# A change to a kernel

A Trainium2 kernel in Tile for eight cores. Each change is traced through the code before it is run; then its result is given, and at the end why.

## The inputs

From the reference program:

~~~python
D_MODEL = 1024
BATCH = 1
SEQ = 2048
DEPTH = 1
HEAD_DIM = 64
A_Q_HEADS = 8
A_KV_HEADS = 2
A_WINDOW = 128
B_GROUPS = ((128, 1), (512, 4), (2048, 16))
B_HEADS_PER_GROUP = 8
A_WIDTH = A_Q_HEADS * HEAD_DIM
B_WIDTH = B_HEADS_PER_GROUP * HEAD_DIM
N_BRANCHES = 2
N_BUCKETS = 32
MAX_DISTANCE = 1024
REL_HEADS = A_Q_HEADS + len(B_GROUPS) * B_HEADS_PER_GROUP
PROJ_SIZES = (A_WIDTH, A_KV_HEADS * HEAD_DIM, A_KV_HEADS * HEAD_DIM,
              len(B_GROUPS) * B_WIDTH, len(B_GROUPS) * B_WIDTH, len(B_GROUPS) * B_WIDTH,
              A_WIDTH, B_WIDTH, N_BRANCHES * D_MODEL)
IN_WIDTH = sum(PROJ_SIZES)
EPS = 1e-6
NEG_INF = -1e30
kernel_name = "hybrid_gated_window_dilated_attention_block"
_drawn_inputs = setup_float32
def setup_float32(seed: int = 0) -> dict:
    key = jax.random.key(0)
    ks = jax.random.split(key, 16)
    f32 = jnp.float32
    x = jax.random.normal(ks[0], (BATCH, SEQ, D_MODEL), f32)
    norm_gain = 1.0 + 0.02 * jax.random.normal(ks[1], (DEPTH, D_MODEL), f32)
    w_in = jax.random.normal(ks[2], (DEPTH, D_MODEL, IN_WIDTH), f32) * D_MODEL ** -0.5
    q_norm_a = 1.0 + 0.02 * jax.random.normal(ks[3], (DEPTH, HEAD_DIM), f32)
    k_norm_a = 1.0 + 0.02 * jax.random.normal(ks[4], (DEPTH, HEAD_DIM), f32)
    q_norm_b = 1.0 + 0.02 * jax.random.normal(ks[5], (DEPTH, HEAD_DIM), f32)
    k_norm_b = 1.0 + 0.02 * jax.random.normal(ks[6], (DEPTH, HEAD_DIM), f32)
    sink_a = 0.5 * jax.random.normal(ks[7], (DEPTH, A_Q_HEADS), f32)
    rel_bias = 0.5 * jax.random.normal(ks[8], (N_BUCKETS, REL_HEADS), f32)
    w_branch_a = jax.random.normal(ks[9], (DEPTH, A_WIDTH, D_MODEL), f32) * A_WIDTH ** -0.5
    w_branch_b = jax.random.normal(ks[10], (DEPTH, B_WIDTH, D_MODEL), f32) * B_WIDTH ** -0.5
    b_merge = 0.1 * jax.random.normal(ks[11], (DEPTH, N_BRANCHES, D_MODEL), f32)
    w_out = jax.random.normal(ks[12], (DEPTH, D_MODEL, D_MODEL), f32) * D_MODEL ** -0.5
    return {"x": x, "norm_gain": norm_gain, "w_in": w_in, "q_norm_a": q_norm_a,
            "k_norm_a": k_norm_a, "q_norm_b": q_norm_b, "k_norm_b": k_norm_b,
            "sink_a": sink_a, "rel_bias": rel_bias, "w_branch_a": w_branch_a,
            "w_branch_b": w_branch_b, "b_merge": b_merge, "w_out": w_out}
def setup_float32(seed=0):
    import zlib
    import numpy as np
    out = dict(_drawn_inputs(seed))
    spreads = {}
    factors = {'norm_gain': 8.0,
     'q_norm_a': 8.0,
     'k_norm_a': 8.0,
     'q_norm_b': 8.0,
     'k_norm_b': 8.0,
     'sink_a': 8.0,
     'rel_bias': 3.027,
     'b_merge': 8.0}
    for name, (base, spread) in spreads.items():
        noise = np.random.default_rng([zlib.crc32(name.encode()), seed]).standard_normal(out[name].shape)
        drawn = base * np.exp(spread * noise) if base else spread * noise
        out[name] = jnp.asarray(drawn.astype(out[name].dtype))
    for name, factor in factors.items():
        out[name] = (out[name] * factor).astype(out[name].dtype)
    return out
def setup_inputs():
    return {k: jnp.asarray(v).astype(jnp.bfloat16) for k, v in setup_float32(0).items()}
~~~

## The kernel

This version passes the check below.

~~~python
import math
import ml_dtypes
import numpy as np
import concourse.bass as bass
from concourse import mybir
from concourse.dve_ops import TENSOR_TENSOR_REDUCE, TENSOR_TENSOR_REDUCE_ADD_MIN
from concourse.libnrt import PhysicalAddress, get_dma_mask_from_physical
from concourse.masks import make_identity
from concourse.replica_groups import logical_to_physical_core_id
F32 = mybir.dt.float32
BF = mybir.dt.bfloat16
FH = mybir.dt.float16
AF = mybir.ActivationFunctionType
OP = mybir.AluOpType
AX = mybir.AxisListType
PSUM = bass.MemoryType.PSUM
DRAM = bass.MemoryType.DRAM
S = 2048
D = 1024
NT = 16
KD = 8
EPS = 1e-6
NEG = -1e30
ALL = [list(range(8))]
DIL = (1, 1, 4, 16)
HALF = (128, 64, 64, 64)
def input_shard_spec():
    return {"sink_a": (None, ("core_a", "core_b", "hbm"))}
def _bucket(rel):
    half = 16
    me = 8
    n = np.abs(rel)
    nf = np.maximum(n, me).astype(np.float32)
    large = me + (
        np.log(nf / np.float32(me)).astype(np.float32)
        / np.float32(math.log(1024 / me))
        * np.float32(half - me)
    ).astype(np.int32)
    large = np.minimum(large, half - 1)
    return (rel > 0).astype(np.int32) * half + np.where(n < me, n, large)
def _onehots():
    oh = np.zeros((33, 4, 512), np.float32)
    j = np.arange(512)
    rel = j - 255
    for g in range(4):
        ok = np.abs(rel) <= HALF[g]
        b = _bucket(rel * DIL[g])
        oh[b[ok], g, j[ok]] = 1.0
        oh[32, g, j[~ok]] = 1.0
    return oh.astype(ml_dtypes.bfloat16)
def kernel(tc, ins, outs):
    nc = tc.nc
    x = ins["x"]
    out = outs[0]
    w_in = ins["w_in"]
    pid = nc.partition_id()
    PE = nc.tensor
    oh_dram = nc.inline_tensor(_onehots(), name="bucket_onehot")
    from contextlib import ExitStack
    with ExitStack() as st:
        cst = st.enter_context(tc.tile_pool(name="cst", bufs=1))
        dram = st.enter_context(tc.tile_pool(name="dram", bufs=1, space=DRAM))
        wk = st.enter_context(tc.tile_pool(name="wk", bufs=2))
        pp = st.enter_context(tc.tile_pool(name="pp", bufs=2, space=PSUM))
        xn = cst.tile([128, 2, D], BF, name="xn", tag="wmg")
        po = nc.sync.snap(pid + 0)
        pa = nc.scalar.snap(pid + 0)
        for j, h, c in ((0, 0, 0), (0, 1, 3), (1, 0, 1), (1, 1, 2)):
            eng, o = (nc.scalar, pa) if h else (nc.sync, po)
            eng.dma_start(
                xn[64 * h : 64 * h + 64, j, :],
                x[0, c * 512 : (c + 1) * 512, :].rearrange("(s i) d -> i s d", i=64)[:, bass.ds(o, 1), :].rearrange(
                    "i s d -> i (s d)"))
        rows = cst.tile([32, 128], BF, name="rows")
        nc.vector.memset(rows[:], 0.0)
        nc.sync.dma_start(rows[0:8, :], ins["norm_gain"][0, :].rearrange("(k p) -> k p", p=128))
        wraw = cst.tile([128, KD, 896], BF, name="wraw", tag="w16a")
        kv = (pid >> 2) * 64
        hd = pid * 64
        def load_w(eng, slot, base, o, n):
            o = eng.snap(o)
            for g in range(n):
                eng.dma_start(
                    wraw[:, :, (slot + g) * 64 : (slot + g + 1) * 64],
                    w_in[0, :, base + 512 * g : base + 512 * g + 512][:, bass.ds(o, 64)].rearrange(
                        "(k p) c -> p k c", p=128),
                )
        load_w(nc.scalar, 0, 0, hd, 1)
        load_w(nc.scalar, 1, 768, hd, 3)
        load_w(nc.scalar, 4, 512, kv, 1)
        load_w(nc.scalar, 5, 2304, hd, 3)
        load_w(nc.scalar, 8, 640, kv, 1)
        load_w(nc.scalar, 9, 3840, hd, 3)
        load_w(nc.scalar, 12, 5376, hd, 2)
        rbh = cst.tile([33, 4], BF, name="rbh")
        nc.vector.memset(rbh[:], NEG)
        nc.sync.dma_start(
            rbh[0:32, :], ins["rel_bias"][:, :].rearrange("b (g h) -> b g h", h=8)[:, :, bass.ds(po, 1)].rearrange(
                "b g h -> b (g h)"))
        oh = cst.tile([33, 4, 512], BF, name="oh", tag="yT")
        nc.sync.dma_start(oh[:], oh_dram[:, :, :])
        hTo = cst.tile([128, 4, 64, KD], FH, name="hTo", tag="hTo")
        hT = cst.tile([128, 4, 8, 64 * KD], FH, name="hT", tag="big")
        xst = ExitStack()
        cc = xst.enter_context(tc.collective(replica_groups=ALL, shared_outs=[hT[:]], sems=4))
        order = ExitStack()
        order.enter_context(tc.manual_schedule(engines={mybir.EngineType.Pool}))
        idf = cst.tile([128, 128], F32, name="idf")
        make_identity(nc, idf[:])
        idb = cst.tile([128, 128], BF, name="idb")
        nc.vector.tensor_copy(idb[:], idf[:])
        idh = cst.tile([128, 128], FH, name="idh")
        eye = nc.vector.tensor_copy(idh[:], idf[:])
        mhalf = cst.tile([128, 8], F32, name="mhalf")
        nc.gpsimd.memset(mhalf[:], -0.5)
        zer = cst.tile([128, 512], BF, name="zer")
        nc.vector.memset(zer[:], 0.0)
        qz = [cst.tile([128, S], FH, name=f"qz{g}") for g in range(4)]
        for g in range(4):
            lo = 64 if g in (0, 2) else 0
            (nc.vector if g < 2 else nc.gpsimd).memset(qz[g][lo : lo + 64, :], 0.0)
        warm = cst.tile([128, 1], F32, name="warm")
        nc.scalar.activation(warm[:], idf[:, 0:1], AF.Tanh)
        def warm_up(n):
            for i in range(n):
                wps = pp.tile([128, 512], F32, name="wps", tag="pq")
                PE.matmul(wps[:], idb[:], zer[:], start=True, stop=True)
        warm_up(6)
        gain = cst.tile([128, KD], F32, name="gain")
        so = cst.tile([128, 2], F32, name="so")
        ro = cst.tile([128, 2], F32, name="ro")
        xop = []
        def put_rows(c):
            j, h = ((0, 0), (1, 0), (1, 1), (0, 1))[c]
            return nc.vector.tensor_tensor(
                hTo[:, c, :, :].rearrange("p i k -> p k i"), xop[j][:, :, 64 * h : 64 * h + 64],
                gain[:].unsqueeze(2).to_broadcast([128, KD, 64]), op=OP.mult)
        for j in range(2):
            junk = wk.tile([128, D], BF, name="junk", tag="ptS")
            with tc.issue_after(eye.ins):
                nc.vector.custom_op(
                    TENSOR_TENSOR_REDUCE, out=junk[:], in0=xn[:, j, :], in1=xn[:, j, :],
                    s0=EPS, s1=1.0 / D, accum_out=so[:, j : j + 1])
            nc.gpsimd.tensor_tensor(ro[:, j : j + 1], so[:, j : j + 1], mhalf[:, 0:1], op=OP.pow)
            xh = wk.tile([128, D], FH, name="xh", tag="ptS")
            nc.vector.tensor_scalar_mul(xh[:], xn[:, j, :], ro[:, j : j + 1])
            ps = pp.tile([128, KD, 128], FH, name="xop", tag="tr")
            if j == 0:
                gps = pp.tile([128, 32], BF, name="gps", tag="acc", bufs=1)
                PE.transpose(gps[:], rows[:], idb[0:32, 0:32])
                nc.vector.tensor_copy(gain[:], gps[:, 0:8])
            for k in range(KD):
                lastp = PE.transpose(ps[:, k, :], xh[:, k * 128 : (k + 1) * 128], idh[:])
            xop.append(ps)
            if j == 0:
                put_rows(0)
        for c in range(1, 4):
            last = put_rows(c)
        def send_rows(c):
            inc = cc.remote_dma_broadcast_einops(
                hT[:, c], hTo[:, c].rearrange("p i k -> p (i k)"), remote_sem=cc.sems[c], repeat="R p f -> S p R f")
            cc.wait_inc(cc.sems[c], inc, acquire=[hT[:, c]])
        send_rows(0)
        send_rows(1)
        late = ExitStack()
        late.enter_context(tc.issue_after(last.ins))
        late.enter_context(tc.issue_after(lastp.ins))
        hTv = hT[:].rearrange("p c r (i k) -> p (c r i) k", k=KD)
        rows2 = cst.tile([32, 128], BF, name="rows2")
        nc.vector.memset(rows2[:], 0.0)
        nc.sync.dma_start(rows2[8:24, :], ins["b_merge"][0].rearrange("g d -> (g d)").rearrange("(k p) -> k p", p=128))
        for col, nm in enumerate(("q_norm_a", "q_norm_b", "k_norm_a", "k_norm_b")):
            nc.sync.dma_start(
                rows2[24 + col : 25 + col, :].rearrange("p (h c) -> p h c", h=2),
                ins[nm][0:1, :].unsqueeze(1).to_broadcast([1, 2, 64]))
        sink_b = cst.tile([128, 1], BF, name="sink_b")
        nc.vector.memset(sink_b[:], 0.0)
        nc.sync.dma_start(sink_b[:], ins["sink_a"][0:1, 0:1].to_broadcast([128, 1]))
        cols = cst.tile([128, 32], F32, name="cols")
        bm = cst.tile([128, 16], F32, name="bm")
        hg = cst.tile([128, 2], F32, name="hg")
        sink = cst.tile([128, 1], F32, name="sink")
        def columns():
            bps = pp.tile([128, 32], BF, name="bps", tag="acc", bufs=1)
            PE.transpose(bps[:], rows2[:], idb[0:32, 0:32])
            nc.vector.tensor_copy(cols[:], bps[:])
            nc.vector.tensor_scalar_mul(bm[:], cols[:, 8:24], 0.5)
            nc.vector.scalar_tensor_tensor(hg[:], cols[:, 24:26], 0.125, cols[:, 26:28], op0=OP.mult, op1=OP.mult)
            nc.vector.tensor_copy(sink[:], sink_b[:])
        kT = cst.tile([128, 2, S], FH, name="kT", tag="kT")
        va = cst.tile([128, NT, 66], BF, name="va")
        vs1 = cst.tile([128, 17, 66], BF, name="vs1")
        vs4 = cst.tile([128, 4, 5, 66], BF, name="vs4")
        vs16 = cst.tile([128, 16, 66], BF, name="vs16")
        nc.gpsimd.memset(va[:, :, 64:65], 1.0)
        nc.gpsimd.memset(vs1[:, :, 64:65], 1.0)
        nc.gpsimd.memset(vs4[:, :, :, 64:65], 1.0)
        nc.gpsimd.memset(vs16[:, :, 64:65], 1.0)
        vd = dram.tile([2, S, 64], BF, name="vd")
        sgT = cst.tile([128, 2, 8, 128], BF, name="sgT")
        nd = [cst.tile([128, NT, 66], F32, name=f"nd{g}") for g in range(3)]
        comb = cst.tile([128, 2, NT, 66], F32, name="comb")
        nd.append(comb[:, 1])
        ndd = dram.tile([2, S, 66], F32, name="ndd")
        bias = [None] * 4
        def make_bias(g):
            bsk = dram.tile([128 * 512 + 512], BF, name=f"bsk{g}")
            lhs = wk.tile([33, 128], BF, name="rbrep")
            nc.vector.tensor_copy(lhs[:], rbh[:, g : g + 1].to_broadcast([33, 128]))
            pl = pp.tile([128, 512], F32, name="pl", tag="sc")
            PE.matmul(pl[:], lhs[:], oh[:, g, :], start=True, stop=True)
            lrep = wk.tile([128, 512], BF, name="lrep", tag="sb", bufs=4)
            nc.vector.tensor_copy(lrep[:], pl[:])
            nc.sync.dma_start(bsk[0 : 128 * 512].rearrange("(p j) -> p j", p=128), lrep[:])
            n = 384 if g == 0 else 256
            bt = cst.tile([128, n], BF, name=f"bias{g}")
            c0 = 255 - (128 if g == 0 else 64)
            src = bsk[c0 : c0 + 128 * 511].rearrange("(p j) -> p j", j=511)[:, 0:n]
            nc.sync.dma_start(bt[:], src)
            bias[g] = bt
        for g in range(4):
            make_bias(g)
        warm_up(6)
        late.close()
        qns = {}
        sgs = {}
        def proj_phases(t):
            pq = pp.tile([128, 512], F32, name="pq", tag="pq")
            for k in range(KD):
                lh = hTv[:, t * 128 : (t + 1) * 128, k]
                mm = PE.matmul(pq[:], lh, wraw[:, k, 0:512], start=(k == 0), stop=(k == KD - 1))
            sq = wk.tile([128, 512], F32, name="sq")
            nc.scalar.activation(sq[:], pq[:], AF.Square)
            s8 = wk.tile([128, 8], F32, name="s8")
            nc.vector.tensor_reduce(s8[:], sq[:].rearrange("p (h c) -> p h c", c=64), axis=AX.X, op=OP.add)
            nc.gpsimd.tensor_scalar(s8[:], s8[:], 1.0 / 64, EPS, op0=OP.mult, op1=OP.add)
            r8 = wk.tile([128, 8], F32, name="r8")
            nc.gpsimd.tensor_tensor(r8[:], s8[:], mhalf[:, 0:8], op=OP.pow)
            yield mm
            pv = pp.tile([128, 384], F32, name="pv", tag="pv", bufs=1)
            for k in range(KD):
                lh = hTv[:, t * 128 : (t + 1) * 128, k]
                PE.matmul(pv[:], lh, wraw[:, k, 512:896], start=(k == 0), stop=(k == KD - 1))
            vz = wk.tile([128, 6, 64], BF, name="vz", bufs=3)
            nc.scalar.activation(vz[:], pv[:].rearrange("p (h c) -> p h c", c=64), AF.Copy)
            th = wk.tile([128, 2, 64], F32, name="th")
            nc.scalar.activation(th[:], pv[:, 256:384].rearrange("p (h c) -> p h c", c=64), AF.Tanh, scale=0.5)
            qn = wk.tile([128, 512], FH, name="qn", bufs=4)
            nc.vector.tensor_tensor(
                qn[:].rearrange("p (h c) -> p h c", c=64), pq[:].rearrange("p (h c) -> p h c", c=64),
                r8[:].unsqueeze(2).to_broadcast([128, 8, 64]), op=OP.mult)
            qns[t] = qn
            sg = wk.tile([128, 2, 64], BF, name="sg", bufs=4)
            nc.vector.scalar_tensor_tensor(sg[:], th[:], 1.0, vz[:, 4:6, :], op0=OP.add, op1=OP.mult)
            sgs[t] = sg
            nc.gpsimd.tensor_copy(va[:, t, 0:64], vz[:, 0, :])
            nc.gpsimd.tensor_copy(vs1[(64 if t else 0) : (128 if t else 64), t, 0:64], vz[0:64, 1, :])
            nc.gpsimd.tensor_copy(vs1[0:64, t + 1, 0:64], vz[64:128, 1, :])
            nc.sync.dma_start(
                vd[:, t * 128 : (t + 1) * 128, :].rearrange("g p d -> p g d"), vz[:, 2:4, :])
            if t % 4 == 1:
                c = t // 4
                if c == 0:
                    nc.sync.dma_start(vs4[0:64, :, 0, 0:64], vd[0, 0:256, :].rearrange("(p r) d -> p r d", r=4))
                else:
                    s4 = 512 * c - 256
                    nc.sync.dma_start(
                        vs4[:, :, c, 0:64], vd[0, s4 : s4 + 512, :].rearrange("(p r) d -> p r d", r=4))
            if t == NT - 1:
                nc.sync.dma_start(vs4[0:64, :, 4, 0:64], vd[0, S - 256 : S, :].rearrange("(p r) d -> p r d", r=4))
                nc.sync.dma_start(vs16[:, :, 0:64], vd[1, :, :].rearrange("(p r) d -> p r d", r=16))
            yield
        def qk_pair(i):
            cs = slice(i * 256, (i + 1) * 256)
            ps = pp.tile([128, 4, 256], FH, name="qkp", tag="tr")
            for b in range(4):
                for j in range(2):
                    PE.transpose(ps[:, b, j * 128 : (j + 1) * 128], qns[2 * i + j][:, b * 128 : (b + 1) * 128], idh[:])
            nc.vector.tensor_copy(kT[:, :, cs], ps[:, 2:4, :])
            nc.scalar.activation(qz[0][0:64, cs], ps[0:64, 0, :], AF.Copy, scale=hg[0:64, 0:1])
            nc.vector.tensor_scalar_mul(qz[1][64:128, cs], ps[64:128, 0, :], hg[64:128, 1:2])
            nc.scalar.activation(qz[2][0:64, cs], ps[0:64, 1, :], AF.Copy, scale=hg[0:64, 1:2])
            nc.vector.tensor_scalar_mul(qz[3][64:128, cs], ps[64:128, 1, :], hg[64:128, 1:2])
            pst = pp.tile([128, 256], BF, name="sgp", tag="tr")
            for j in range(2):
                PE.transpose(pst[:, j * 128 : (j + 1) * 128], sgs[2 * i + j][:].rearrange("p h c -> p (h c)"), idb[:])
            nc.vector.tensor_scalar_mul(
                sgT[:, :, i], pst[:].rearrange("p (n j) -> p j n", j=2), 0.5)
        def a_tile(t):
            k0 = max(0, t - 1)
            k1 = min(NT, t + 2)
            blocks = [((kb - k0) * 128, 128, va[:, kb, 0:65]) for kb in range(k0, k1)]
            return (0, t, qz[0][:, t * 128 : (t + 1) * 128], kT[:, 0, k0 * 128 : k1 * 128],
                    (k1 - k0) * 128, (k0 - t + 1) * 128, blocks)
        def win_tile(g, col, q_ap, k_fn, ln, j, vblk):
            lo = max(0, 128 * j - 64)
            hi = min(ln, 128 * j + 192)
            o = 64 if j == 0 else 128
            blocks = [(0, o, vblk(j, o)), (o, hi - lo - o, vblk(j + 1, hi - lo - o))]
            return (g, col, q_ap, k_fn(lo, hi), hi - lo, lo - (128 * j - 64), blocks)
        def g1_tile(t):
            return win_tile(1, t, qz[1][:, t * 128 : (t + 1) * 128], lambda lo, hi: kT[:, 0, lo:hi], S, t,
                            lambda b, rows: vs1[0:rows, b, 0:65])
        def g4_tile(m):
            j, r = divmod(m, 4)
            k4 = kT[:, 1, :].rearrange("p (n r) -> p r n", r=4)
            q4 = qz[2][:].rearrange("p (n r) -> p r n", r=4)
            return win_tile(2, m, q4[:, r, 128 * j : 128 * (j + 1)], lambda lo, hi: k4[:, r, lo:hi], 512, j,
                            lambda b, rows: vs4[0:rows, r, b, 0:65])
        def g16_tile(r):
            k16 = kT[:, 1, :].rearrange("p (n r) -> p r n", r=16)
            q16 = qz[3][:].rearrange("p (n r) -> p r n", r=16)
            return (3, r, q16[:, r, :], k16[:, r, :], 128, 64, [(0, 128, vs16[:, r, 0:65])])
        def attend(tiles):
            for phase in attend_phases(tiles):
                pass
        def attend_phases(tiles):
            n = len(tiles)
            bank = None
            probs = []
            scores = []
            for g, col, q_ap, k_ap, nk, b0, blocks in tiles:
                if bank is None or used + nk > 512:
                    bank = pp.tile([128, 512], F32, name="sps", tag="sc")
                    used = 0
                PE.matmul(bank[:, used : used + nk], q_ap, k_ap, start=True, stop=True)
                scores.append(bank[:, used : used + nk])
                used += nk
            for (g, col, q_ap, k_ap, nk, b0, blocks), ps in zip(tiles, scores):
                sb = wk.tile([128, 384], F32, name="sb", bufs=4)
                nm = nd[g][:, col, 65:66]
                nc.vector.custom_op(
                    TENSOR_TENSOR_REDUCE_ADD_MIN,
                    out=sb[:, 0:nk], in0=ps, in1=bias[g][:, b0 : b0 + nk],
                    s0=3.0e38, s1=-1.0, accum_out=nm)
                p = wk.tile([128, 384], FH, name="pr", bufs=4)
                nc.scalar.activation(p[:, 0:nk], sb[:, 0:nk], AF.Exp, bias=nm, scale=-1.0)
                probs.append(p)
            yield
            pt = pp.tile([128, 8, 128], FH, name="ptp", tag="tr")
            nb = 0
            where = []
            for (g, col, q_ap, k_ap, nk, b0, blocks), p in zip(tiles, probs):
                for o, rows, v_ap in blocks:
                    PE.transpose(pt[0:rows, nb, :], p[:, o : o + rows], idh[:])
                    where.append((nb, rows))
                    nb += 1
            ptS = wk.tile([128, 8, 128], FH, name="ptS", bufs=2)
            if all(rows == 128 for _, rows in where):
                nc.vector.tensor_copy(ptS[:, 0:nb, :], pt[:, 0:nb, :])
            else:
                for b, rows in where:
                    nc.vector.tensor_copy(ptS[0:rows, b, :], pt[0:rows, b, :])
            yield
            acc = pp.tile([128, 4, 65], F32, name="acc", tag="acc", bufs=1)
            nb = 0
            for i, (g, col, q_ap, k_ap, nk, b0, blocks) in enumerate(tiles):
                for bi, (o, rows, v_ap) in enumerate(blocks):
                    PE.matmul(acc[:, i, :], ptS[0:rows, nb, :], v_ap,
                              start=(bi == 0), stop=(bi == len(blocks) - 1))
                    nb += 1
            gs = [t[0] for t in tiles]
            if all(g == gs[0] for g in gs):
                c0 = tiles[0][1]
                dc = tiles[1][1] - c0
                nc.scalar.copy(nd[gs[0]][:, c0 : c0 + dc * (n - 1) + 1 : dc, 0:65], acc[:, 0:n, :])
            else:
                for i, t in enumerate(tiles):
                    nc.scalar.copy(nd[t[0]][:, t[1], 0:65], acc[:, i, :])
            yield
        def store_nd(g, c):
            if g == 1:
                d = ndd[0, c * 512 : (c + 1) * 512, :].rearrange("(t p) d -> p t d", p=128)
            else:
                d = ndd[1, c * 512 : (c + 1) * 512, :].rearrange("(p r) d -> p r d", r=4)
            nc.sync.dma_start(d, nd[g][:, 4 * c : 4 * c + 4, :])
        wmg = cst.tile([128, 2, KD, D], BF, name="wmg", tag="wmg")
        def after_x(dst):
            nc.gpsimd.tensor_copy(dst, hT[:, 3, 7, 511:512])
        def load_wmg(b):
            for i in range(2):
                after_x(wmg[:, b, 0, i * 512 : i * 512 + 1])
                nc.sync.dma_start(
                    wmg[:, b, :, i * 512 : (i + 1) * 512],
                    w_in[0, :, 6400 + b * D + i * 512 : 6400 + b * D + i * 512 + 512].rearrange(
                        "(k p) c -> p k c", p=128))
        xo = cst.tile([128, 2, D], BF, name="xo")
        hTg = cst.tile([128, 256 * KD], FH, name="hTg", tag="hTo")
        hTov = hTg[:].rearrange("p (n j k) -> p j n k", n=128, j=2)
        def load_xo():
            after_x(xo[:, 0, 0:1])
            after_x(xo[:, 1, 0:1])
            o = nc.sync.snap(pid * 256)
            xs = x[0, bass.ds(o, 256), :].rearrange("(n j) d -> j n d", j=2)
            for j in range(2):
                nc.sync.dma_start(xo[:, j, :], xs[j])
            o = nc.sync.snap(pid * 2048)
            nc.sync.dma_start(
                hTg[:], hT[:].rearrange("p c r f -> p (c r f)")[:, bass.ds(o, 2048)])
        gT = cst.tile([128, 16, 256], FH, name="gT")
        def gate_block(i):
            ps = pp.tile([128, 256], F32, name="mgp", tag="pq")
            for k in range(KD):
                PE.matmul(ps[:].rearrange("p (j n) -> p j n", j=2), wmg[:, i // 8, k, (i % 8) * 128 : (i % 8 + 1) * 128], hTov[:, :, :, k],
                          start=(k == 0), stop=(k == KD - 1))
            nc.scalar.activation(gT[:, i, :], ps[:], AF.Tanh, bias=bm[:, i : i + 1], scale=0.5)
        proj = [proj_phases(t) for t in range(NT)]
        for s in range(NT + 4):
            tiles = []
            i = s - 4
            if 0 <= i < NT:
                tiles += [a_tile(i), g1_tile(i)]
            m = s - 8
            if 0 <= m < NT:
                tiles.append(g4_tile(m))
            att = attend_phases(tiles) if tiles else iter(())
            next(att, None)
            if s < NT:
                mm = next(proj[s])
                if s == 1:
                    with tc.issue_after(mm.ins):
                        columns()
            if s % 2 == 0 and 2 <= s <= NT:
                qk_pair(s // 2 - 1)
            next(att, None)
            if s < NT:
                next(proj[s])
            next(att, None)
            if s in (1, 3):
                send_rows((s + 3) // 2)
            if s == 3:
                xst.close()
            if s == 5:
                load_wmg(0)
            if s == 6:
                load_xo()
            if s == 8:
                load_wmg(1)
            if 0 <= i < NT and i % 4 == 3:
                store_nd(1, i // 4)
            if 0 <= m < NT and m % 4 == 3:
                store_nd(2, m // 4)
        order.close()
        wlate = cst.tile([128, 2 * 4 * D + KD * D], BF, name="wlate", tag="big")
        wbr = wlate[:, 0 : 8 * D].rearrange("p (b h d) -> p b h d", b=2, h=4)
        wo = wlate[:, 8 * D :].rearrange("p (k d) -> p k d", k=KD)
        def load_wbr(b, after):
            v = ins["w_branch_b" if b else "w_branch_a"][0].rearrange("(u s p) d -> u p s d", u=2, p=64)
            nc.vector.tensor_copy(wbr[:, b, 0, 0:1], after)
            nc.sync.dma_start(wbr[0:64, b], v[b])
            nc.sync.dma_start(wbr[64:128, b], v[1 - b])
        attend([g4_tile(m) for m in range(12, 16)])
        store_nd(2, 3)
        load_wbr(0, vs16[:, 15, 63:64])
        yT = cst.tile([128, 2, 8, 128], BF, name="yT", tag="yT")
        yRA = cst.tile([128, 2, 8, 128], BF, name="yRA")
        yRB = cst.tile([128, 2, 8, 128], BF, name="yRB")
        yst = ExitStack()
        cy = yst.enter_context(
            tc.collective(replica_groups=ALL, shared_outs=[yRA[:], yRB[:]], sems=4, stream="y"))
        def exchange(b, j):
            hs = slice(64 * b, 64 * b + 64)
            dst = (yRB if b else yRA)[hs, j]
            inc = cy.remote_dma_broadcast_einops(
                dst, yT[hs, j], remote_sem=cy.sems[2 * b + j], rearrange="R p S f -> S p R f")
            cy.wait_inc(cy.sems[2 * b + j], inc, acquire=[dst])
        l16 = [cst.tile([128, 16, 66], F32, name=f"l16{g}", tag=f"nd{g + 1}") for g in range(2)]
        for g in range(2):
            nc.sync.dma_start(l16[g][:], ndd[g, :, :].rearrange("(p r) d -> p r d", r=16))
        load_wbr(1, l16[1][:, 15, 63:64])
        nc.vector.tensor_copy(wo[:, 0, 0:1], l16[1][:, 15, 63:64])
        nc.sync.dma_start(wo, ins["w_out"][0].rearrange("(k p) c -> p k c", p=128))
        n1, n4 = l16
        B65 = [128, 16, 65]
        m14 = comb[:, 0, :, 65]
        nc.vector.tensor_tensor(m14, n1[:, :, 65], n4[:, :, 65], op=OP.min)
        e2 = cst.tile([128, 2, 16], F32, name="e2")
        nc.vector.tensor_tensor(e2[:, 0], m14, n1[:, :, 65], op=OP.subtract)
        nc.vector.tensor_tensor(e2[:, 1], m14, n4[:, :, 65], op=OP.subtract)
        nc.scalar.activation(e2[:], e2[:], AF.Exp)
        nc.vector.tensor_tensor(n1[:, :, 0:65], n1[:, :, 0:65], e2[:, 0].unsqueeze(2).to_broadcast(B65), op=OP.mult)
        nc.gpsimd.tensor_tensor(n4[:, :, 0:65], n4[:, :, 0:65], e2[:, 1].unsqueeze(2).to_broadcast(B65), op=OP.mult)
        nc.vector.tensor_tensor(comb[:, 0, :, 0:65], n1[:, :, 0:65], n4[:, :, 0:65], op=OP.add)
        oBC = cst.tile([128, 4, 2, 4, 64], BF, name="oBC", tag="qz1")
        def merge(g):
            j, h = g // 2, g % 2
            o = slice(8 * h + j, 8 * h + j + 7, 2)
            mx, den = comb[:, :, o, 65], comb[:, :, o, 64]
            mm = wk.tile([128, 4], F32, name="mm")
            nc.vector.tensor_tensor(mm[:], mx[:, 0], mx[:, 1], op=OP.min)
            f2 = wk.tile([128, 2, 4], F32, name="f2")
            nc.vector.tensor_tensor(f2[:], mm[:].unsqueeze(1).to_broadcast([128, 2, 4]), mx, op=OP.subtract)
            nc.scalar.activation(f2[:], f2[:], AF.Exp)
            dd = wk.tile([128, 2, 4], F32, name="dd")
            nc.vector.tensor_tensor(dd[:], f2[:], den, op=OP.mult)
            ds = wk.tile([128, 4], F32, name="ds")
            nc.vector.tensor_tensor(ds[:], dd[:, 0], dd[:, 1], op=OP.add)
            nc.vector.reciprocal(ds[:], ds[:])
            nc.vector.tensor_tensor(f2[:], f2[:], ds[:].unsqueeze(1).to_broadcast([128, 2, 4]), op=OP.mult)
            nc.vector.tensor_tensor(
                oBC[:, g], comb[:, :, o, 0:64], f2[:].unsqueeze(3).to_broadcast([128, 2, 4, 64]), op=OP.mult)
            yp = pp.tile([128, 4, 128], F32, name="ypb", tag="sc")
            for r in range(4):
                for b in range(2):
                    PE.matmul(yp[64:128, r, :], oBC[:, g, b, r, :], idb[:],
                              start=(r == 0 and b == 0), stop=(b == 1), skip_group_check=True)
            r8 = slice(4 * h, 4 * h + 4)
            nc.vector.tensor_tensor(
                yT[64:128, j].rearrange("p s (q r) -> p (s q) r", r=8)[:, :, r8],
                yp[64:128].rearrange("p r q -> p q r"),
                sgT[64:128, j].rearrange("p s (u r) -> p (s u) r", r=8)[:, :, r8], op=OP.mult)
            if g % 2 == 1:
                exchange(1, j)
        for g in range(4):
            attend([g16_tile(8 * (g % 2) + 2 * r + g // 2) for r in range(4)])
            if g:
                merge(g - 1)
        merge(3)
        esk = cst.tile([128, NT], F32, name="esk")
        nc.scalar.activation(esk[:], nd[0][:, :, 65], AF.Exp, bias=sink[:], scale=1.0)
        nc.vector.tensor_tensor(esk[:], esk[:], nd[0][:, :, 64], op=OP.add)
        ca = cst.tile([128, NT], F32, name="ca")
        nc.vector.reciprocal(ca[:], esk[:])
        oa = cst.tile([128, NT, 64], BF, name="oa", tag="qz0")
        nc.gpsimd.tensor_tensor(oa[:], nd[0][:, :, 0:64], ca[:].unsqueeze(2).to_broadcast([128, NT, 64]), op=OP.mult)
        for c in range(4):
            yp = pp.tile([128, 512], F32, name="ypa", tag="pv", bufs=1)
            for j in range(4):
                PE.matmul(yp[0:64, j * 128 : (j + 1) * 128], oa[:, 4 * c + j, :], idb[:],
                          start=(j == 0), stop=True, skip_group_check=True)
            yv = yp[0:64, :].rearrange("p (n j) -> p j n", j=2)
            for j in range(2):
                nc.vector.tensor_tensor(
                    yT[0:64, j, 2 * c : 2 * c + 2].rearrange("p s n -> p (s n)"), yv[:, j],
                    sgT[0:64, j, 2 * c : 2 * c + 2].rearrange("p s n -> p (s n)"), op=OP.mult)
        for j in range(2):
            exchange(0, j)
            nc.scalar.copy(yRA[64:128, j, 0:4, :], yRA[0:64, j, 4:8, :])
        yst.close()
        for i in range(16):
            gate_block(i)
        taA = cst.tile([128, KD, 256], F32, name="taA")
        for i in range(0, KD, 2):
            pa = pp.tile([128, 2, 256], F32, name="pa", tag="tr")
            for u in range(2):
                for h in range(4):
                    PE.matmul(pa[:, u, :].rearrange("p (j n) -> p j n", j=2), wbr[:, 0, h, (i + u) * 128 : (i + u + 1) * 128], yRA[:, :, h, :],
                              start=(h == 0), stop=(h == 3))
            nc.vector.scalar_tensor_tensor(taA[:, i : i + 2], gT[:, i : i + 2, :], 1.0, pa[:], op0=OP.add, op1=OP.mult)
        mT = cst.tile([128, KD, 256], BF, name="mT", tag="kT")
        ob = cst.tile([128, 2, D], BF, name="ob", tag="qz3")
        full = cst.tile([128, 4, 7, 512], BF, name="full", tag="wmg")
        Pool, SP = mybir.EngineType.Pool, mybir.EngineType.SP
        with tc.collective(replica_groups=ALL, shared_outs=[full[:]], sems=4, stream="out") as cc:
            cc.wait_entry_barrier(synchronizes=[full[:]])
            for j in range(2):
                js = slice(j * 128, (j + 1) * 128)
                nc.vector.tensor_copy(yRB[0:64, j, 0:4, :], yRB[64:128, j, 4:8, :])
                for q in range(2):
                    pb = pp.tile([128, 4, 128], F32, name="pb", tag="tr")
                    for u in range(4):
                        i = 4 * q + u
                        for h in range(4):
                            PE.matmul(pb[:, u, :], wbr[:, 1, h, i * 128 : (i + 1) * 128], yRB[:, j, h, :],
                                      start=(u == 0 and h == 0), stop=(h == 3), skip_group_check=True)
                    tb = wk.tile([128, 4, 128], F32, name="tb", tag="sq")
                    nc.vector.scalar_tensor_tensor(
                        tb[:], gT[:, 8 + 4 * q : 12 + 4 * q, js], 1.0, pb[:], op0=OP.add, op1=OP.mult)
                    nc.vector.tensor_tensor(mT[:, 4 * q : 4 * q + 4, js], tb[:], taA[:, 4 * q : 4 * q + 4, js], op=OP.add)
                for hf in range(2):
                    cs = slice(hf * 512, (hf + 1) * 512)
                    ps = pp.tile([128, 512], F32, name="op", tag="sc")
                    for k in range(KD):
                        PE.matmul(ps[:], mT[:, k, js], wo[:, k, cs], start=(k == 0), stop=(k == KD - 1))
                    nc.vector.scalar_tensor_tensor(ob[:, j, cs], ps[:], 0.5, xo[:, j, cs], op0=OP.mult, op1=OP.add)
                    n = 2 * j + hf
                    for arm in tc.SwitchCoreId([Pool, SP], n=128):
                        r = arm.logical % 8
                        first = arm.logical - r
                        phys = [logical_to_physical_core_id(first + q, arm.node_id_4) for q in range(8)]
                        masks = [get_dma_mask_from_physical(p, phys[0]) for p in phys]
                        if r:
                            to = PhysicalAddress.from_phys(phys[0])
                            cc.remote_dma(full[:, n, r - 1, :], ob[:, j, cs], remote_sem=cc.sems[n],
                                          pid=to.pnc, routing_id=to.rid, dma_engine_mask=masks[r])
                        else:
                            inc = sum(bin(m).count("1") for m in masks[1:])
                            cc.wait_inc(cc.sems[n], inc, acquire=[full[:, n]])
                            ov = out[0, :, cs].rearrange("(s n j) d -> j n s d", s=8, j=2)[j]
                            nc.sync.dma_start(ov[:, 0, :], ob[:, j, cs])
                            nc.sync.dma_start(ov[:, 1:4, :], full[:, n, 0:3])
                            nc.sync.dma_start(ov[:, 4:8, :], full[:, n, 3:7])
~~~

## The check

Each version is built for the chip and then run in the instruction-level simulator with its race detector on. The run must end, and the outputs must be finite and agree with the reference within bounds. A version can fail by a data race, a semaphore race, a deadlock, NaN or inf, wrong values, a read of memory that it has not written, or a refusal by the build. The simulator fills memory that was never written with NaN and refuses most reads of bytes that still belong to an earlier tile. Tile gives a tile its slot at its first write; tiles of one tag take their slots in the order in which the code first writes them, while other ready work may be reordered; a deadlock over slots is found when the kernel is built.

## Change 1, to the kernel above

~~~diff
--- before.py
+++ after.py
@@ -161,7 +161,6 @@
                 hT[:, c], hTo[:, c].rearrange("p i k -> p (i k)"), remote_sem=cc.sems[c], repeat="R p f -> S p R f")
             cc.wait_inc(cc.sems[c], inc, acquire=[hT[:, c]])
         send_rows(0)
-        send_rows(1)
         late = ExitStack()
         late.enter_context(tc.issue_after(last.ins))
         late.enter_context(tc.issue_after(lastp.ins))
@@ -186,7 +185,6 @@
             nc.vector.tensor_copy(cols[:], bps[:])
             nc.vector.tensor_scalar_mul(bm[:], cols[:, 8:24], 0.5)
             nc.vector.scalar_tensor_tensor(hg[:], cols[:, 24:26], 0.125, cols[:, 26:28], op0=OP.mult, op1=OP.mult)
-            nc.vector.tensor_copy(sink[:], sink_b[:])
         kT = cst.tile([128, 2, S], FH, name="kT", tag="kT")
         va = cst.tile([128, NT, 66], BF, name="va")
         vs1 = cst.tile([128, 17, 66], BF, name="vs1")
@@ -404,8 +402,28 @@
                 PE.matmul(ps[:].rearrange("p (j n) -> p j n", j=2), wmg[:, i // 8, k, (i % 8) * 128 : (i % 8 + 1) * 128], hTov[:, :, :, k],
                           start=(k == 0), stop=(k == KD - 1))
             nc.scalar.activation(gT[:, i, :], ps[:], AF.Tanh, bias=bm[:, i : i + 1], scale=0.5)
+        yT = cst.tile([128, 2, 8, 128], BF, name="yT", tag="yT")
+        def finish_a(c):
+            t4 = slice(4 * c, 4 * c + 4)
+            esk = wk.tile([128, 4], F32, name="esk")
+            nc.scalar.activation(esk[:], nd[0][:, t4, 65], AF.Exp, bias=sink[:], scale=1.0)
+            nc.gpsimd.tensor_tensor(esk[:], esk[:], nd[0][:, t4, 64], op=OP.add)
+            ca = wk.tile([128, 4], F32, name="ca")
+            nc.vector.reciprocal(ca[:], esk[:])
+            oa = wk.tile([128, 4, 64], BF, name="oa")
+            nc.gpsimd.tensor_tensor(
+                oa[:], nd[0][:, t4, 0:64], ca[:].unsqueeze(2).to_broadcast([128, 4, 64]), op=OP.mult)
+            yp = pp.tile([128, 512], F32, name="ypa", tag="sc")
+            for j in range(4):
+                PE.matmul(yp[0:64, j * 128 : (j + 1) * 128], oa[:, j, :], idb[:],
+                          start=(j == 0), stop=True, skip_group_check=True)
+            yv = yp[0:64, :].rearrange("p (n j) -> p j n", j=2)
+            for j in range(2):
+                nc.vector.tensor_tensor(
+                    yT[0:64, j, 2 * c : 2 * c + 2].rearrange("p s n -> p (s n)"), yv[:, j],
+                    sgT[0:64, j, 2 * c : 2 * c + 2].rearrange("p s n -> p (s n)"), op=OP.mult)
         proj = [proj_phases(t) for t in range(NT)]
-        for s in range(NT + 4):
+        for s in range(NT):
             tiles = []
             i = s - 4
             if 0 <= i < NT:
@@ -417,7 +435,7 @@
             next(att, None)
             if s < NT:
                 mm = next(proj[s])
-                if s == 1:
+                if s == 2:
                     with tc.issue_after(mm.ins):
                         columns()
             if s % 2 == 0 and 2 <= s <= NT:
@@ -426,11 +444,12 @@
             if s < NT:
                 next(proj[s])
             next(att, None)
-            if s in (1, 3):
-                send_rows((s + 3) // 2)
-            if s == 3:
+            if s in (0, 2, 4):
+                send_rows(s // 2 + 1)
+            if s == 4:
                 xst.close()
             if s == 5:
+                nc.vector.tensor_copy(sink[:], sink_b[:])
                 load_wmg(0)
             if s == 6:
                 load_xo()
@@ -440,6 +459,8 @@
                 store_nd(1, i // 4)
             if 0 <= m < NT and m % 4 == 3:
                 store_nd(2, m // 4)
+            if s in (8, 12):
+                finish_a(s // 4 - 2)
         order.close()
         wlate = cst.tile([128, 2 * 4 * D + KD * D], BF, name="wlate", tag="big")
         wbr = wlate[:, 0 : 8 * D].rearrange("p (b h d) -> p b h d", b=2, h=4)
@@ -449,10 +470,15 @@
             nc.vector.tensor_copy(wbr[:, b, 0, 0:1], after)
             nc.sync.dma_start(wbr[0:64, b], v[b])
             nc.sync.dma_start(wbr[64:128, b], v[1 - b])
+        qk_pair(7)
+        attend([g4_tile(m) for m in range(8, 12)])
+        store_nd(2, 2)
+        finish_a(2)
+        attend([g1_tile(i) for i in range(12, 16)])
+        store_nd(1, 3)
         attend([g4_tile(m) for m in range(12, 16)])
         store_nd(2, 3)
         load_wbr(0, vs16[:, 15, 63:64])
-        yT = cst.tile([128, 2, 8, 128], BF, name="yT", tag="yT")
         yRA = cst.tile([128, 2, 8, 128], BF, name="yRA")
         yRB = cst.tile([128, 2, 8, 128], BF, name="yRB")
         yst = ExitStack()
@@ -473,69 +499,55 @@
         n1, n4 = l16
         B65 = [128, 16, 65]
         m14 = comb[:, 0, :, 65]
+        e2 = cst.tile([128, 2, 16], F32, name="e2")
         nc.vector.tensor_tensor(m14, n1[:, :, 65], n4[:, :, 65], op=OP.min)
-        e2 = cst.tile([128, 2, 16], F32, name="e2")
-        nc.vector.tensor_tensor(e2[:, 0], m14, n1[:, :, 65], op=OP.subtract)
-        nc.vector.tensor_tensor(e2[:, 1], m14, n4[:, :, 65], op=OP.subtract)
+        nc.gpsimd.tensor_tensor(e2[:, 0], m14, n1[:, :, 65], op=OP.subtract)
+        nc.gpsimd.tensor_tensor(e2[:, 1], m14, n4[:, :, 65], op=OP.subtract)
         nc.scalar.activation(e2[:], e2[:], AF.Exp)
-        nc.vector.tensor_tensor(n1[:, :, 0:65], n1[:, :, 0:65], e2[:, 0].unsqueeze(2).to_broadcast(B65), op=OP.mult)
+        nc.gpsimd.tensor_tensor(n1[:, :, 0:65], n1[:, :, 0:65], e2[:, 0].unsqueeze(2).to_broadcast(B65), op=OP.mult)
         nc.gpsimd.tensor_tensor(n4[:, :, 0:65], n4[:, :, 0:65], e2[:, 1].unsqueeze(2).to_broadcast(B65), op=OP.mult)
-        nc.vector.tensor_tensor(comb[:, 0, :, 0:65], n1[:, :, 0:65], n4[:, :, 0:65], op=OP.add)
-        oBC = cst.tile([128, 4, 2, 4, 64], BF, name="oBC", tag="qz1")
-        def merge(g):
-            j, h = g // 2, g % 2
-            o = slice(8 * h + j, 8 * h + j + 7, 2)
-            mx, den = comb[:, :, o, 65], comb[:, :, o, 64]
-            mm = wk.tile([128, 4], F32, name="mm")
-            nc.vector.tensor_tensor(mm[:], mx[:, 0], mx[:, 1], op=OP.min)
-            f2 = wk.tile([128, 2, 4], F32, name="f2")
-            nc.vector.tensor_tensor(f2[:], mm[:].unsqueeze(1).to_broadcast([128, 2, 4]), mx, op=OP.subtract)
-            nc.scalar.activation(f2[:], f2[:], AF.Exp)
-            dd = wk.tile([128, 2, 4], F32, name="dd")
-            nc.vector.tensor_tensor(dd[:], f2[:], den, op=OP.mult)
-            ds = wk.tile([128, 4], F32, name="ds")
-            nc.vector.tensor_tensor(ds[:], dd[:, 0], dd[:, 1], op=OP.add)
-            nc.vector.reciprocal(ds[:], ds[:])
-            nc.vector.tensor_tensor(f2[:], f2[:], ds[:].unsqueeze(1).to_broadcast([128, 2, 4]), op=OP.mult)
-            nc.vector.tensor_tensor(
-                oBC[:, g], comb[:, :, o, 0:64], f2[:].unsqueeze(3).to_broadcast([128, 2, 4, 64]), op=OP.mult)
-            yp = pp.tile([128, 4, 128], F32, name="ypb", tag="sc")
-            for r in range(4):
-                for b in range(2):
-                    PE.matmul(yp[64:128, r, :], oBC[:, g, b, r, :], idb[:],
-                              start=(r == 0 and b == 0), stop=(b == 1), skip_group_check=True)
-            r8 = slice(4 * h, 4 * h + 4)
-            nc.vector.tensor_tensor(
-                yT[64:128, j].rearrange("p s (q r) -> p (s q) r", r=8)[:, :, r8],
-                yp[64:128].rearrange("p r q -> p q r"),
-                sgT[64:128, j].rearrange("p s (u r) -> p (s u) r", r=8)[:, :, r8], op=OP.mult)
-            if g % 2 == 1:
-                exchange(1, j)
-        for g in range(4):
-            attend([g16_tile(8 * (g % 2) + 2 * r + g // 2) for r in range(4)])
-            if g:
-                merge(g - 1)
-        merge(3)
-        esk = cst.tile([128, NT], F32, name="esk")
-        nc.scalar.activation(esk[:], nd[0][:, :, 65], AF.Exp, bias=sink[:], scale=1.0)
-        nc.vector.tensor_tensor(esk[:], esk[:], nd[0][:, :, 64], op=OP.add)
-        ca = cst.tile([128, NT], F32, name="ca")
-        nc.vector.reciprocal(ca[:], esk[:])
-        oa = cst.tile([128, NT, 64], BF, name="oa", tag="qz0")
-        nc.gpsimd.tensor_tensor(oa[:], nd[0][:, :, 0:64], ca[:].unsqueeze(2).to_broadcast([128, NT, 64]), op=OP.mult)
-        for c in range(4):
-            yp = pp.tile([128, 512], F32, name="ypa", tag="pv", bufs=1)
-            for j in range(4):
-                PE.matmul(yp[0:64, j * 128 : (j + 1) * 128], oa[:, 4 * c + j, :], idb[:],
-                          start=(j == 0), stop=True, skip_group_check=True)
-            yv = yp[0:64, :].rearrange("p (n j) -> p j n", j=2)
-            for j in range(2):
-                nc.vector.tensor_tensor(
-                    yT[0:64, j, 2 * c : 2 * c + 2].rearrange("p s n -> p (s n)"), yv[:, j],
-                    sgT[0:64, j, 2 * c : 2 * c + 2].rearrange("p s n -> p (s n)"), op=OP.mult)
+        nc.gpsimd.tensor_tensor(comb[:, 0, :, 0:65], n1[:, :, 0:65], n4[:, :, 0:65], op=OP.add)
+        for i in (12, 14):
+            attend([a_tile(i), a_tile(i + 1)])
+        finish_a(3)
         for j in range(2):
             exchange(0, j)
             nc.scalar.copy(yRA[64:128, j, 0:4, :], yRA[0:64, j, 4:8, :])
+        oBC = cst.tile([128, 2, 2, 8, 64], BF, name="oBC", tag="qz1")
+        def merge(j):
+            o = slice(j, 16, 2)
+            mx, den = comb[:, :, o, 65], comb[:, :, o, 64]
+            mm = wk.tile([128, 8], F32, name="mm")
+            nc.vector.tensor_tensor(mm[:], mx[:, 0], mx[:, 1], op=OP.min)
+            f2 = wk.tile([128, 2, 8], F32, name="f2")
+            nc.vector.tensor_tensor(f2[:], mm[:].unsqueeze(1).to_broadcast([128, 2, 8]), mx, op=OP.subtract)
+            nc.scalar.activation(f2[:], f2[:], AF.Exp)
+            dd = wk.tile([128, 2, 8], F32, name="dd")
+            nc.vector.tensor_tensor(dd[:], f2[:], den, op=OP.mult)
+            ds = wk.tile([128, 8], F32, name="ds")
+            nc.vector.tensor_tensor(ds[:], dd[:, 0], dd[:, 1], op=OP.add)
+            nc.vector.reciprocal(ds[:], ds[:])
+            nc.vector.tensor_tensor(f2[:], f2[:], ds[:].unsqueeze(1).to_broadcast([128, 2, 8]), op=OP.mult)
+            for h in range(2):
+                oh4 = slice(8 * h + j, 8 * h + j + 7, 2)
+                nc.vector.tensor_tensor(
+                    oBC[:, j, :, 4 * h : 4 * h + 4], comb[:, :, oh4, 0:64],
+                    f2[:, :, 4 * h : 4 * h + 4].unsqueeze(3).to_broadcast([128, 2, 4, 64]), op=OP.mult)
+                yp = pp.tile([128, 4, 128], F32, name="ypb", tag="sc")
+                for r in range(4):
+                    for b in range(2):
+                        PE.matmul(yp[64:128, r, :], oBC[:, j, b, 4 * h + r, :], idb[:],
+                                  start=(r == 0 and b == 0), stop=(b == 1), skip_group_check=True)
+                r8 = slice(4 * h, 4 * h + 4)
+                nc.vector.tensor_tensor(
+                    yT[64:128, j].rearrange("p s (q r) -> p (s q) r", r=8)[:, :, r8],
+                    yp[64:128].rearrange("p r q -> p q r"),
+                    sgT[64:128, j].rearrange("p s (u r) -> p (s u) r", r=8)[:, :, r8], op=OP.mult)
+            exchange(1, j)
+        for j in range(2):
+            for h in range(2):
+                attend([g16_tile(8 * h + 2 * r + j) for r in range(4)])
+            merge(j)
         yst.close()
         for i in range(16):
             gate_block(i)
~~~

### Trace

1. The hunks, in diff order.
   - `send_rows(1)` leaves the prologue: touches `hTo[:, 1]`, `hT[:, 1]`, `cc.sems[1]`.
   - `sink` copy leaves `columns()`.
   - New `yT` position (tag "yT") and `finish_a(c)`: new `wk` tags `esk`, `ca`, `oa`; `ypa` moves from PSUM tag "pv" to "sc".
   - Loop shrinks from `range(NT + 4)` to `range(NT)`; `columns()` moves to s = 2.
   - Sends occur at s = 0, 2, 4 for chunks 1, 2, 3; `xst.close()` at s = 4; `sink` copied at s = 5; `finish_a` at s = 8, 12.
   - After the loop: `qk_pair(7)`, g4 tiles 8–11, `finish_a(2)`, g1 tiles 12–15, two stores.
   - `e2` and the n1/n4 combination move mostly to Pool; a tiles 12–15, `finish_a(3)` and `exchange(0, j)` come before the group-16 work.
   - `merge` takes 8 columns per call; `oBC` is [128,2,2,8,64], tag "qz1".

2. Sends. `hT` is [128, c, r, i·k], so chunk c holds tokens 512c..512c+511, tiles 4c..4c+3. Is every chunk sent in the code before its first read? Chunk 1: sent at the end of s=0, read at s=4. Chunk 2: s=2, read at s=8, and by the `hTg` load at s=6. Chunk 3: s=4, read at s=12, and by `after_x` (`hT[:, 3, 7, 511:512]`) at s=5 and the `hTg` load at s=6. All follow `cc.wait_inc(cc.sems[c], inc, acquire=[hT[:, c]])`, and each chunk keeps its own semaphore, so no wait can be met by another chunk's increments.

3. Can Pool block across cores? Pool is held to code order by `tc.manual_schedule`. Chunk 1 now sits behind Pool work of `proj_phases(0)`, which needs chunk 0 from all cores. Every core issues `send_rows(0)` before that work. At s=5 `after_x` waits for chunk 3, whose send at s=4 precedes it on every core. No core's send of a chunk needs that same chunk or one sent later, so no cycle forms. `hTg` (tag "hTo") is first written at s=6, after the last send's read of `hTo`.

4. `columns()` at s=2. It writes `hg`, first read by `qk_pair(0)`, called later in that same s=2. `bm` is read by `gate_block` much later. Its `bps` uses the single "acc" slot, and the first `acc` comes at s=4. `mm` is the last pq matmul of tile 2, emitted before. `sink` is written at s=5, first read in `finish_a(0)` at s=8; `sink_b` is loaded in the prologue. Closed.

5. Coverage of the shortened loop. At s=15: i=11, m=7, projection 15 complete. `qk_pair` runs at s=2..14 for pairs 0..6; the added `qk_pair(7)` takes `qns[14]`, `qns[15]` (4 buffers, live). a tiles: 0–11 in the loop, 12–15 later. g1: 0–11 and 12–15. g4: 0–7, 8–11, 12–15. Stores: (1,0..2) at i=3,7,11 and (2,0..1) at m=3,7; then (2,2), (1,3), (2,3). All eight chunks of `ndd` are written before the `l16` loads.

6. Key ranges. `a_tile(11)` at s=15 reads keys of tiles 10–12; pair 6 (tiles 12, 13) was written at s=14. `g4_tile(8)`: j=2, lo=192, hi=448, which is tokens up to 1792 = 7·256, pairs 0–6; `vs4` chunk 3 was loaded at t=13. `g4_tile(12)`: hi=512, pair 7 and chunk 4 (t=15) are in place. `g1_tile(15)`: lo=1856, hi=2048, nk=192, blocks 128 and 64 rows; `vs1` block 16 rows 0–63 come from t=15.

7. Shapes of the new `attend` calls. g4 8–11: 4×256 in two sc banks, 8 blocks in `ptp`, 4 `sb`/`pr` buffers. g1 12–15: 512 and 448 columns, 8 blocks; unequal rows take the per-block copy. a pair (12,13): 384 each, two banks, 6 blocks; (14,15): 384 and 256, 5 blocks. `dc` = 1, so the nd slice has two columns for n=2, matching `acc[:, 0:2, :]`.

8. `finish_a`. c=0 at s=8 reads nd[0] columns 0–3, the last written at s=7. Column 65 comes from `accum_out`, columns 0–64 from the ACT copy before the third `yield`, and three `next(att, None)` reach it. sgT pairs 0, 1 date from s=2, 4. c=1 at s=12: tiles 4–7, pairs 2, 3. c=2: tiles 8–11, pairs 4, 5. c=3: tiles 12–15, pairs 6, 7. All written.

9. `finish_a` operands. The Pool instructions touch only `esk`, `nd`, `oa`, `ca`, all SBUF; the Trainium skill's PSUM page bars Pool from PSUM, and `yp` is read by DVE alone. The DVE products have one PSUM input. Does reuse of an sc bank upset accumulation? `start=(j == 0)` clears the bank's bits in the two quadrants written, and j=1..3 hit disjoint columns with clear bits, so they overwrite, as the same PSUM page describes. A later score matmul uses `start=True`.

10. Slots and PSUM. Tags pq 2, pv 1, tr 2, sc 2, acc 1 make 8 banks, unchanged. `ypa` is one bank and is drained by two DVE reads. `yT` replaces `oh`, last read in `make_bias`, before s=8. `oBC` (qz1) is first written after g1 tile 15 is done. `l16[0]` (nd1) follows `store_nd(1, 3)`. qz0 is no longer reused, so a tiles 12–15 still read valid q. `mT` (kT) comes after all g16 work. No slot waits on a later access.

11. SBUF space is near the limit, so bytes per partition. cst: wmg 32768, big 32768, w16a 14336, four qz 16384, kT 8192, va/vs1/vs4/vs16 about 9108, three nd 12672, comb 8448, gT 8192, taA 8192, yT/hTo/sgT/xo/yRA/yRB 24576, biases 2304, identities, zer and small tiles about 3200: roughly 181150. wk: ptS 4096, sb 6144, sq 4096, qn 4096, pr 3072, vz 2304, th 1024, sg 1024, rbrep 512, s8/r8 128, merge tiles 384, new esk/ca/oa 64+64+1024: 28032. Total about 209180 against about 208 KiB (224 − 16 KiB). It fits by under 4 KiB; net growth is about 1.2 KiB.

12. Combination on Pool. `e2`, the n1 product and the add use SBUF fp32 tensors; m14 is produced by DVE and ordered by the framework. Pool-to-Pool reads stay in the same partitions, so the cross-core warning in the Trainium skill's GPSIMD page does not bite.

13. `merge(j)`. `o = slice(j, 16, 2)` has 8 columns; position 4h+r corresponds to tile 8h+2r+j, exactly the tiles attended for h=0, 1 just before. `oh4` selects 8h+j..8h+j+6 by 2, and `f2[:, :, 4h:4h+4]` matches it. `oBC[:, j, b, 4h+r]` feeds `yp[64:128, r]`, as old `g = 2j+h` did. The f2 broadcast has three free dims, as comb's operand already has. Both h halves are written before `exchange(1, j)`.

14. Exchanges. `exchange(0, j)` reads `yT[0:64, j]` after `finish_a(3)` and waits on sems 0, 1; `exchange(1, j)` uses sems 2, 3 and rows 64–127. The sends of b=0 need nothing from b=1 on any core. The ACT copy of `yRA` waits only for arrivals all cores have sent. No shared semaphore, no cycle.

15. Weighing. No fault was found. The riskiest new access is `finish_a(0)` inside the loop, writing `yT` over `oh` and reading `nd[0]`/`sink`; `make_bias` ending before the loop and the s=5 copy of `sink` close it. Residual risk is the narrow SBUF margin and unseen collective internals. The forecast is a pass.

Verdict before the run: it passes the check (chance of passing: 85 in 100).

### Result

The version passed the check.

## Why change 1 passed

A near version read memory that it had not written, or went out of bounds:

~~~text
concourse.bass_interp.WorkerFailure: Worker process crashed during simulation: 1 (exit code 1), 2 (exit code 1), 3 (exit code 1), 4 (exit code 1), 5 (exit code 1), 6 (exit code 1), 7 (exit code 1), 8 (exit code 1)
Worker 1 raised RuntimeError: Attempt to read data for sbuf tensor kT_236 (id: 36) accessed memory that's partially uninitialized
(The other workers' errors are in this exception's `raised`, and on stderr.)
~~~

From that version to this one:

~~~diff
--- before.py
+++ after.py
@@ -471,4 +471,5 @@
             nc.sync.dma_start(wbr[0:64, b], v[b])
             nc.sync.dma_start(wbr[64:128, b], v[1 - b])
+        qk_pair(7)
         attend([g4_tile(m) for m in range(8, 12)])
         store_nd(2, 2)
~~~

The place where the near version breaks is the loop cut from `range(NT + 4)` to `range(NT)`. In the earlier kernel the condition `2 <= s <= NT` gave `qk_pair(7)` at s = 16. Now s stops at 15, so the loop writes only pairs 0 to 6, that is columns 0 to 1791 of `kT`. The separate `qk_pair(7)` after the loop writes columns 1792 to 2047, the same columns of all four `qz`, and `sgT[:, :, 7]`.

The near version lacks just that line, and its message names `kT` as "partially uninitialized". The message does not name the reader. In code order `g4_tile(8)` to `g4_tile(11)` stay safe: their keys end before 448 in steps of 4, so at token 1791 at the latest. `g1_tile(12)` ends before 1728. `g1_tile(13)` takes keys 1600 to 1855, whose last 64 were never written, so it is likely the read that stopped. `g4_tile(12)` and `a_tile(13)` would need them too.

With the line present, every reader of those columns comes after it in the code, and Tile orders the reads behind the writes. The deciding rule comes from the check and the message: memory must be written before it is read. The rest follows from the code's indices.

The trace in hindsight. The forecast was right. Steps 5 and 6 decided it: they listed pairs 0 to 6 for the loop, gave pair 7 to the added `qk_pair(7)`, and matched the key ranges of the moved tiles to them. The recounted numbers hold, among them the end of `g4_tile(8)` at 1792, the eight PSUM banks and the SBUF sum near 209180 bytes. Step 15 ranked `finish_a(0)` as the riskiest access, while the near run shows the omitted `qk_pair(7)` to be an actual failure. The pass settles the two doubts left open there, the narrow SBUF margin and the unseen collective internals, for the build and simulator only; a chip was not run.

To carry over. When a pipelined loop is shortened and its tail written out after it, list each guarded call the lost trips made, and check that each is restored before the first reader of what it wrote.
